# A change to a kernel

A Trainium2 kernel in raw Bass for eight cores. Each change is traced through the code before it is run; then its result is given, and at the end why.

## The inputs

From the reference program:

~~~python
D_MODEL = 1024
BATCH = 1
SEQ = 512
DEPTH = 1
DEC_BATCH = 1
DEC_SEQ = 32
PAST_LEN = 1024
CHUNK = 64
EPS = 1e-6
H_A = 8
Q_LORA = 384
KV_LORA = 256
NOPE = 64
ROPE = 32
V_A = 64
ROPE_THETA = 10000.0
Q_BLOCK = 128
MLA_SCALE = (NOPE + ROPE) ** -0.5
H_B = 8
DH_B = 64
BAND_PREV = 8
BAND = (BAND_PREV + 1) * CHUNK
WINDOW_B = BAND_PREV * CHUNK
REL_CLIP = 256
BAND_SCALE = DH_B ** -0.5
PEER_HEADS = 8
N_KEYS = 128
N_EXPERTS = N_KEYS * N_KEYS
D_KEY = 256
TOPK = 16
PEER_BLOCK = 128
PLE_DIM = 256
IN_SPLITS = (Q_LORA, KV_LORA, ROPE, H_B * DH_B, H_B * DH_B, H_B * DH_B, D_MODEL, D_MODEL)
IN_COLS = sum(IN_SPLITS)
kernel_name = "hybrid_mla_band_peer_stream_step"
_drawn_inputs = setup_inputs
def setup_inputs(seed: int = 0) -> dict:
    key = jax.random.key(seed)
    ks = iter(jax.random.split(key, 40))
    nrm = lambda shape, s=1.0: jax.random.normal(next(ks), shape, jnp.float32) * s
    gain = lambda shape: 1.0 + nrm(shape, 0.05)
    wb = min(WINDOW_B, PAST_LEN)
    return {
        "x_prompt": nrm((BATCH, SEQ, D_MODEL)),
        "x_sample": nrm((DEC_BATCH, DEC_SEQ, D_MODEL)),
        "cache_latent": nrm((DEPTH, DEC_BATCH, PAST_LEN, KV_LORA)),
        "cache_krope": nrm((DEPTH, DEC_BATCH, PAST_LEN, ROPE)),
        "cache_band_k": nrm((DEPTH, DEC_BATCH, wb, H_B, DH_B)),
        "cache_band_v": nrm((DEPTH, DEC_BATCH, wb, H_B, DH_B)),
        "p_prompt": nrm((DEPTH, BATCH, SEQ, PLE_DIM)),
        "p_sample": nrm((DEPTH, DEC_BATCH, DEC_SEQ, PLE_DIM)),
        "g_mix": gain((DEPTH, D_MODEL)),
        "w_in": nrm((DEPTH, D_MODEL, IN_COLS), D_MODEL ** -0.5),
        "g_q_lora": gain((DEPTH, Q_LORA)),
        "g_kv_lora": gain((DEPTH, KV_LORA)),
        "w_uq": nrm((DEPTH, Q_LORA, H_A * (NOPE + ROPE)), Q_LORA ** -0.5),
        "w_uk": nrm((DEPTH, KV_LORA, H_A, NOPE), KV_LORA ** -0.5),
        "w_uv": nrm((DEPTH, KV_LORA, H_A, V_A), KV_LORA ** -0.5),
        "rel_bias": nrm((DEPTH, H_B, 2 * REL_CLIP + 1), 0.1),
        "w_a_proj": nrm((DEPTH, H_A * V_A, D_MODEL), (H_A * V_A) ** -0.5),
        "w_b_proj": nrm((DEPTH, H_B * DH_B, D_MODEL), (H_B * DH_B) ** -0.5),
        "w_out": nrm((DEPTH, D_MODEL, D_MODEL), D_MODEL ** -0.5),
        "g_ffn": gain((DEPTH, D_MODEL)),
        "w_query": nrm((DEPTH, D_MODEL, PEER_HEADS * D_KEY), D_MODEL ** -0.5),
        "sub_keys": nrm((DEPTH, PEER_HEADS, 2, N_KEYS, D_KEY // 2), (D_KEY // 2) ** -0.5),
        "expert_u": nrm((DEPTH, N_EXPERTS, D_MODEL), D_MODEL ** -0.5),
        "expert_v": nrm((DEPTH, N_EXPERTS, D_MODEL), 0.5),
        "g_ple": gain((DEPTH, D_MODEL)),
        "w_ple_gate": nrm((DEPTH, D_MODEL, D_MODEL), D_MODEL ** -0.5),
        "w_ple_proj": nrm((DEPTH, PLE_DIM, D_MODEL), PLE_DIM ** -0.5),
        "g_final": gain((D_MODEL,)),
    }
def setup_inputs(seed=0):
    import zlib
    import numpy as np
    out = dict(_drawn_inputs(seed))
    spreads = {}
    factors = {'g_q_lora': 4.268, 'rel_bias': 3.13, 'g_ple': 6.317}
    for name, (base, spread) in spreads.items():
        noise = np.random.default_rng([zlib.crc32(name.encode()), seed]).standard_normal(out[name].shape)
        drawn = base * np.exp(spread * noise) if base else spread * noise
        out[name] = __import__('jax').numpy.asarray(drawn.astype(out[name].dtype))
    for name, factor in factors.items():
        out[name] = (out[name] * factor).astype(out[name].dtype)
    return out
~~~

## The kernel

This version passes the check below. Parts that the changes do not touch are left out, as marked.

~~~python
from contextlib import ExitStack
import numpy as np
import concourse.bass as bass
from concourse import mybir
F32 = mybir.dt.float32
F32R = mybir.dt.float32r
U32 = mybir.dt.uint32
ALU = mybir.AluOpType
ACT = mybir.ActivationFunctionType
AXX = mybir.AxisListType.X
AXXY = mybir.AxisListType.XY
CORES = 8
P = 128
D = 1024
KD = D // P
SEQ, SAMP, PAST = 512, 32, 1024
T = SEQ + SAMP
H2 = T // 2
CH = SEQ // CORES
OS = SAMP // CORES
R = CH + OS
OWN = SEQ - CH
QL, KVL, NOPE, ROPE = 384, 256, 64, 32
HEADS, PAIRS = 8, 4
# ... lines 25 to 30 left out
WIN = 512
# ... lines 32 to 38 left out
TT = 5
# ... lines 40 to 47 left out
PANELS = [("latent", 1), ("bk", 3), ("cq", 2), ("gate0", 4), ("up", 0), ("gate1", 1), ("bq", 2), ("gate2", 4), ("gate3", 1),
          ("bv", 0), ("mla_cache", 2), ("uv_bias", 4), ("band_cache", 3), ("a_proj", 1), ("b_proj", 0), ("out0", 2),
# ... lines 50 to 52 left out
USED = {"latent": [("lat_out", 5), ("squared", KD)], "cq": [("cq_out", 1)], "gate0": [("gate_out", 1)], "up": [("qlat_out", 4)],
        "gate1": [("gate_out", 2)], "bq": [("bq_out", 1)], "gate2": [("gate_out", 3)], "gate3": [("gate_out", 4)],
        "bk": [("bandK_out", 2 * PAIRS)], "bv": [("bandV_out", TT)], "mla_cache": [("sample_mixed", 1)],
# ... lines 56 to 59 left out
HALF = D // 2
GATE_PARTS = (slice(0, 352), slice(352, HALF))
# ... lines 62 to 71 left out
def schedule():
# ... lines 73 to 88 left out
    steps = both("query", 0) + [("rows", 0)] + both("score", 0) + both("repeat", 0) + [("norm", 0)]
# ... lines 90 to 95 left out
def rows_of(t):
    return P if t < TT - 1 else SAMP
# ... lines 98 to 100 left out
        last = nc.tensor.matmul(out, lhs, rhs, start=j == 0, stop=j == n - 1)
    return last
def layer(nc, d):
    with ExitStack() as outer:
        named = {}
        def S(name):
            if name not in named:
                named[name] = outer.enter_context(nc.semaphore(name))
            return named[name]
        def sb(c, name, shape, dtype=F32):
            return c.enter_context(nc.sbuf_tensor(name, shape, dtype))
        ps = outer.enter_context(nc.psum_tensor("banks", [P, 8, 512], F32))
# ... lines 113 to 121 left out
        with ExitStack() as c:
            h_low = sb(c, "h_low", [P, KD, T], F32R)
            with ExitStack() as first:
                rot = sb(first, "rot", [P, TT, 2 * ROPE])
                rope_k = sb(first, "rope_k", [P, TT, 2 * ROPE])
# ... lines 127 to 143 left out
            bandV = sb(c, "bandV", [P, TT, HEADS * 64])
            lat = sb(c, "lat", [P, TT, LATU])
            rcol = sb(c, "rcol", [P, 8])
# ... lines 147 to 150 left out
            kr4 = sb(c, "kr4", [P, TT, P])
# ... lines 152 to 181 left out
            h_high = sb(c, "h_high", [P, KD, T], F32R)
            w_high = sb(c, "w_high", [P, KD, 512], F32R)
        with ExitStack() as c:
            ple1 = sb(c, "ple1", [P, KD, HALF])
# ... lines 186 to 211 left out
            g_fin = sb(c, "g_fin", [R, D])
            g_fin2 = sb(c, "g_fin_halves", [P, HALF])
            y_sample = sb(c, "y_sample", [P, D])
            x = sb(c, "x_sample", [R, D])
            x2 = sb(c, "x_halves", [P, HALF])
            pT = sb(c, "pT", [P, 2, R])
# ... lines 218 to 223 stand in the diff
            spent = qT[:, :, :, :].rearrange("p j s r -> p (j s r)")
            value2 = hfT[:, :, :].rearrange("p c t -> p (c t)")[:, 0:HALF]
            hpT, gate2 = spent[:, 0:HALF].rearrange("p (c t) -> p c t", c=KD), spent[:, HALF:2 * HALF]
            square2, y2 = buf[:, 0, 0:HALF], gate2
            gate_sample = repS
        def slot_in(name):
# ... lines 230 to 237 left out
        mcT, mc = panel("mla_cache", NC, PAST), panel("mla_cache", PAST // P, KVL, 2048)
        uv = panel("uv_bias", NC, 512)
        bias = panel("uv_bias", PAIRS, SEQ, 1024)
        bcK, bcV = panel("band_cache", PAIRS, WIN), panel("band_cache", 4, 512, 2048)
        ple_gate = [panel("ple0", KD, HALF), ple1]
        steps = schedule()
# ... lines 244 to 249 stand in the diff
            return x_in[c // 2][:, c % 2, :]
        def squared(c):
            return square[:, c if c < 2 else 1 + (c - 1) % 3, :]
        B_AT = [(b, slice(j * R, (j + 1) * R)) for b, n in ((2, 4), (3, 2), (4, 2)) for j in range(n)]
        OUT_AT = [(b, slice(j * R, (j + 1) * R)) for b, n in ((6, 4), (7, 2), (0, 1), (1, 1)) for j in range(n)]
        def columns(bank, n, width=R):
            return ps[:, bank, 0:n * width].rearrange("p (m t) -> p m t", m=n)
        def halves(i):
            return slice(i * H2, (i + 1) * H2)
# ... lines 259 to 264 left out
        with nc.Block("layer") as block:
            @block.sync
            def _(sp):
                def load(tile, name, sem):
                    sp.dma_start(tile, d[name]).then_inc(S(sem), 16)
                def load_panel(name):
                    before = [n for n, s in PANELS if s == SLOT_OF[name]]
                    if name != before[0]:
                        for sem, value in USED[before[before.index(name) - 1]]:
                            sp.wait_ge(S(sem), value)
                    width = 3072 if name == "uv_bias" else d[name].shape[1]
                    sp.dma_start(ring[:, SLOT_OF[name], 0:width], d[name][:, 0:width]).then_inc(slot_in(name)[0], 16)
                def load_half(name, n):
                    cut = slice(SLOT // 2 * n, SLOT // 2 * (n + 1))
                    sem, value = HALVES[name][n]
                    sp.wait_ge(S(sem), value)
                    sp.dma_start(ring[:, SLOT_OF[name], cut], d[name][:, cut]).then_inc(slot_in(name)[0], 16)
                load(gain[:, :], "gains", "gain_in")
                latent_rows = d["latent"].rearrange("p (c n) -> p c n", c=KD)
                for i in range(4):
                    sp.dma_start(x_in[i], d["xT"][:, 2 * i:2 * i + 2, :]).then_inc(S(f"x_in{i}"), 16)
                    cut = slice(2 * i, 2 * i + 2)
                    sp.dma_start(latw[:, cut, :], latent_rows[:, cut, 0:LATU]).then_inc(S(f"x_in{i}"), 16)
                half = W_CUT * 512
                sp.dma_start(ring[:, SLOT_OF["bk"], 0:half], d["bk"][:, 0:half]).then_inc(S("bk_first_in"), 16)
                load(const[:, :], "consts", "const_in")
                sp.dma_start(ring[:, SLOT_OF["bk"], half:2 * half], d["bk"][:, half:2 * half]).then_inc(slot_in("bk")[0], 16)
                for name in ("cq", "gate0"):
                    load_panel(name)
                load(rope_k[:, :, :], "rope_k", "rope_in")
                load(rope_q[:, :], "rope_q", "rope_in")
                load(gkv[:, :], "gkv", "rope_in")
                sp.wait_ge(S("squared"), KD)
                sp.wait_ge(S("high_ready"), KD)
                sp.wait_ge(S("tail_ready"), KD)
                sp.wait_ge(S("low_ready"), KD)
                for name in ("up", "gate1", "bq"):
                    load_panel(name)
                load(krS[:, 0:PAST], "cache_krT", "tables_in")
                load(mask[:, :], "mask", "tables_in")
                sp.dma_start(xT[:, :, :], d["xT"][:, :, OWN:OWN + R]).then_inc(S("tables_in"), 16)
                for name in ("gate2", "gate3", "bv"):
                    load_panel(name)
                sp.wait_ge(S("pool_step"), 9)
                for a in range(4):
                    first = 3072 + BANDR * a
                    sp.dma_start(biasS[SR * a:SR * (a + 1), 0:BANDR], d["uv_bias"][0:SR, first:first + BANDR]).then_inc(S("bias_in"), 16)
                sp.dma_start(biasS[0:SR, BANDR:BANDR + SAMP], d["uv_bias"][0:SR, 3072 + WIN:3072 + BANDK]).then_inc(S("bias_in"), 16)
                sp.wait_ge(S("latent_ready"), TT)
                sp.dma_start(d["o_latent"][0:CH, :], lat[CH:P, 3, 0:KVL]).then_inc(S("own_out"), 16)
                sp.dma_start(d["o_latent"][CH:R, :], lat[0:OS, 4, 0:KVL]).then_inc(S("own_out"), 16)
                sp.wait_ge(S("krope_ready"), 1)
                sp.dma_start(d["o_krope"][0:CH, :], kr4[CH:P, 3, 0:ROPE]).then_inc(S("own_out"), 16)
                sp.dma_start(d["o_krope"][CH:R, :], kr4[0:OS, 4, 0:ROPE]).then_inc(S("own_out"), 16)
                sp.dma_start(d["o_kept"], d["band_kept"]).then_inc(S("results_out"), 16)
                for name in ("mla_cache", "uv_bias", "band_cache", "a_proj"):
                    load_panel(name)
# ... lines 322 to 337 stand in the diff
                load_panel("query1")
                load(g_fin[:, :], "g_fin", "last_in")
                load(pT[:, :, :], "pT", "last_in")
                load(g_fin2[:, :], "g_fin2", "last_in")
                for name in ("query2", "query3", "ple0"):
                    load_panel(name)
                sp.wait_ge(S("sample_y_ready"), 1)
                sp.dma_start(d["o_y"][sr, :], y_sample[sr, :]).then_inc(S("results_out"), 16)
                sp.wait_ge(S("y_ready"), 1)
                for n in range(2):
                    sp.dma_start(d["o_y"][0:CH, HALF * n:HALF * (n + 1)], y2[CH * n:CH * (n + 1), :]).then_inc(S("results_out"), 16)
                sp.wait_ge(S("results_out"), 64)
            @block.gpsimd
            def _(pool):
# ... lines 352 to 364 left out
                for c in range(KD):
                    pool.wait_ge(S(f"x_in{c // 2}"), 32)
                    nc.gpsimd.tensor_scalar(h_tail[:, c, :], x_of(c)[:, OWN:T], gain[:, G_MIX + c:G_MIX + c + 1], None, ALU.mult
                                            ).then_inc(S("tail_ready"), 1)
                for n, name in ((2, "bk"), (4, "bv")):
                    pool.wait_ge(S("high_ready"), KD + n)
                    if name == "bv":
                        pool.wait_ge(S("bandV_out"), 1)
                    nc.gpsimd.tensor_tensor(low(name)[:, POOL_CUT:KD, :], panel(name, KD, 512)[:, POOL_CUT:KD, :],
                                            w_high[:, POOL_CUT:KD, :].bitcast(F32), ALU.subtract).then_inc(S("tail_ready"), 1)
                pool.wait_ge(S("tables_in"), 16 * 3)
                pool.wait_ge(S("bandV_out"), TT)
# ... lines 377 to 405 left out
            def _(pe):
# ... lines 407 to 413 left out
                for c in range(KD):
                    pe.wait_ge(S("lat_high_ready" if c > 1 else "lat_first_ready"), max(1, c // 2))
                    pe.wait_ge(S("high_ready"), c + 1)
                    for t in range(TT - 1):
                        nc.tensor.matmul(ps[:, 2 + t, 0:LATU], h_high[:, c, t * P:(t + 1) * P], lat_high[:, c, :],
                                         start=c == 0, stop=False)
                    pe.wait_ge(S("low_ready"), c + 1)
                    for t in range(TT - 1):
                        nc.tensor.matmul(ps[:, 2 + t, 0:LATU], h_low[:, c, t * P:(t + 1) * P], lat_high[:, c, :],
                                         start=False, stop=False)
                    pe.wait_ge(S("lat_low_ready"), c // 2 + 1)
                    for t in range(TT - 1):
                        last = nc.tensor.matmul(ps[:, 2 + t, 0:LATU], h_high[:, c, t * P:(t + 1) * P], lat_low[:, c, :],
# ... lines 427 to 429 left out
                pe.wait_ge(S("tail_ready"), KD)
# ... lines 431 to 437 left out
                for j, first, (t0, m) in [(i, 0, (i * P, P)) for i in range(TT - 1)] + [(TT - 1, 32 * a, (SEQ, SAMP)) for a in range(4)]:
# ... lines 439 to 444 left out
                def two_tiles(bank, at, w, col, rows, start, stop):
                    for n in range(2):
                        last = nc.tensor.matmul(ps[64 * n:64 * n + 64, bank, at], w[:, col + 64 * n:col + 64 * n + 64], rows,
                                                start=start, stop=stop)
                    return last
                def column_out(bank, w, rows, m, first=0):
                    for c in range(rows.shape[1]):
                        last = two_tiles(bank, slice(m * R, (m + 1) * R), w[:, c, :], first + m * P, rows[:, c, :],
                                         c == 0, c == rows.shape[1] - 1)
                    return last
                def columns_out(bank, w, rows, n, first=0):
                    for m in range(n):
                        last = column_out(bank, w, rows, m, first)
                    return last
                def band_keys(i, n):
                    b, half = i // 2, i % 2
                    out, f, t = ps[:, 1 - half, 0:H2], slice(b * P, (b + 1) * P), halves(half)
                    if n == 0:
                        if i == 0:
                            pe.wait_ge(S("high_ready"), KD + 2)
                        if i == 1:
                            pe.wait_ge(S("rooted"), 2)
                        if i >= 2:
                            pe.wait_ge(S("bandK_in"), i - 1)
                        for c in range(KD):
                            nc.tensor.matmul(out, w_high[:, c, f], h_high[:, c, t], start=c == 0, stop=False)
                    if n == 1:
                        for c in range(KD):
                            nc.tensor.matmul(out, w_high[:, c, f], h_low[:, c, t], start=False, stop=False)
                    if n == 2:
                        for c in range(KD):
                            if i == 0 and c in (0, W_CUT):
                                pe.wait_ge(S("low_ready"), KD + (1 if c == 0 else 2))
                            if i == 0 and c == POOL_CUT:
                                pe.wait_ge(S("tail_ready"), KD + 1)
                            last = nc.tensor.matmul(out, low("bk")[:, c, f], h_high[:, c, t], start=False, stop=c == KD - 1)
                        last.then_inc(S("bandK_out"), 1)
                def keys_beside(i, bank, w, rows, n, between=None):
                    for m in range(n):
# ... lines 484 to 487 left out
                        if m == 0:
                            yield
                        last = column_out(bank, w, rows, m)
                    yield last
                def gate_beside(i, gate, bank, between=None):
                    by = keys_beside(i, bank, panel(f"gate{gate}", KD, 512), hn, 4, between)
# ... lines 494 to 516 stand in the diff
                    w = panel("bv", KD, 512)
                    for c in range(KD):
                        for a in range(4):
                            last = nc.tensor.matmul(ps[32 * a:32 * a + SAMP, 1, 0:P], h_tail[:, c, SEQ - OWN:T - OWN],
                                                    w[:, c, a * P:(a + 1) * P], start=c == 0, stop=c == KD - 1)
                    last.then_inc(S("bandV_out"), 1)
                for n in range(3):
# ... lines 524 to 534 left out
                pe.wait_ge(S("lat_in"), TT)
# ... lines 536 to 552 left out
                for f in range(NC):
                    for j in range(PAIRS):
                        for hh in range(2):
                            r = slice(64 * hh, 64 * hh + 64)
# ... lines 557 to 565 left out
                pe.wait_ge(S("latent_ready"), TT)
# ... lines 567 to 603 left out
                def turn_prob(j, bank):
                    for b in range(4):
                        last = turned(ps[:, bank, b * P:(b + 1) * P], prob[:, j, b * P:(b + 1) * P], P)
                    last.then_inc(S("prob_turned"), 1)
# ... lines 608 to 625 left out
                for j in range(PAIRS):
                    two = slice(2 * j, 2 * j + 2)
                    for f in range(NC):
                        nc.tensor.matmul(ps[:, MLA_BANK[j], :], qlP[:, f, two, :].rearrange("p h t -> p (h t)"), cT[:, f, :],
                                         start=f == 0, stop=False)
                for j in range(PAIRS):
                    r = slice(ROPE * j, ROPE * (j + 1))
# ... lines 633 to 639 stand in the diff
                for n in range(2):
                    for a in range(4):
                        nc.tensor.matmul(ps[32 * a:32 * a + SR, 3, 0:KVL], probTS[0][:, 2 * a + n, :], mc[:, 2 * a + n, :],
# ... lines 643 to 649 stand in the diff
                for p in range(PAIRS):
                    for a in range(4):
                        nc.tensor.matmul(ps[32 * a:32 * a + SR, 7, 0:BANDR], qbS[:, SR * p:SR * (p + 1)],
# ... lines 653 to 678 stand in the diff
                    if j == 2:
                        pe.wait_ge(S("sample_weighed"), 2)
                    if j == 3:
                        pe.wait_ge(S("oS_in"), 1)
                    for hh in range(2):
                        r = slice(64 * hh, 64 * hh + 64)
                        last = nc.tensor.matmul(ps[r, j, :], qbT[r, j, :], bandK[r, j, 0:SEQ], start=True, stop=True)
# ... lines 686 to 689 left out
                pe.wait_ge(S("probT_even_in"), 2)
                pe.wait_ge(S("probT_odd_in"), 2)
# ... lines 692 to 696 left out
                for j in range(2):
                    pe.wait_ge(S("band_ready"), j + 1)
                    pe.wait_ge(S("biased"), 4 + j)
                    turn_prob(j, 2 + j)
# ... lines 701 to 703 left out
                for hd in range(HEADS):
                    r = slice(64 * (hd % 2), 64 * (hd % 2) + 64)
# ... lines 706 to 708 left out
                for j in range(2, PAIRS):
                    pe.wait_ge(S("band_ready"), j + 1)
                    pe.wait_ge(S(("probT_even_in", "probT_odd_in")[j % 2]), 3)
                    turn_prob(j, 2 + j % 2)
                pe.wait_ge(S("oS_in"), 2)
                pe.wait_ge(S("probT_even_in"), 4)
                pe.wait_ge(S("probT_odd_in"), 4)
                for hd in range(HEADS):
                    r = slice(64 * (hd % 2), 64 * (hd % 2) + 64)
                    last = accumulate(nc, ps[r, 7, (hd // 2) * CH:(hd // 2 + 1) * CH],
                                      [(bandV[:, b, hd * 64:(hd + 1) * 64], probT[:, b, hd * CH:(hd + 1) * CH]) for b in range(4)])
# ... lines 720 to 750 left out
                def rows_in(sample):
                    if not sample:
                        pe.wait_ge(S("x_ready"), 4)
                    for c in range(KD // 2):
                        for n in range(2):
                            if sample:
                                out, rows = ps[sr, 4 + n, c * P:(c + 1) * P], xT[:, 4 * n + c, CH:R]
                            else:
                                out, rows = ps[64 * n:64 * n + 64, 0, c * P:(c + 1) * P], xT[:, 4 * n + c, 0:CH]
                            nc.tensor.matmul(out, rows, const[:, C_IDENT:C_IDENT + P], start=c == 0, stop=False)
# ... lines 761 to 782 left out
                def query_of(j):
# ... lines 784 to 787 left out
                    for m in range(4):
                        for c in range(KD):
                            if j == 0 and m == 0:
                                pe.wait_ge(S("hfT_in"), c + 1)
                            last = two_tiles(2 + j % 2, slice(m * R, (m + 1) * R), w[:, c, :], m * P, hfT[:, c, :],
                                             c == 0, c == KD - 1)
                    last.then_inc(S("query_out"), 1)
                def scores(u):
                    if u == 0:
                        pe.wait_ge(S("ffn_in"), 16)
                    if u >= 2:
                        pe.wait_ge(S("score_in"), u - 1)
                    if u != SAMPLE_UNIT:
                        j = pair_of(u)
                        pe.wait_ge(S("qT_in"), j + 1)
                        for hh in range(2):
                            r = slice(64 * hh, 64 * hh + 64)
                            for s in range(2):
                                last = nc.tensor.matmul(ps[r, 6 + u % 2, s * NK:(s + 1) * NK],
                                                        qT[:, j, s, r], keys[:, 2 * (2 * j + hh) + s, :],
                                                        start=True, stop=True)
                    else:
                        pe.wait_ge(S("qTS_in"), PAIRS)
                        for s in range(2):
                            last = accumulate(nc, ps[0:SR, 6 + u % 2, s * NK:(s + 1) * NK],
                                              [(qTS[:, s, SR * hd:SR * (hd + 1)], keys[:, 2 * hd + s, :]) for hd in range(HEADS)])
                    last.then_inc(S("route_scored"), 1)
                def value():
                    pe.wait_ge(S("last_in"), 16 * 5)
                    pe.wait_ge(S("ffn_rooted"), 1)
                    for c in range(2):
                        for n in range(2):
                            last = nc.tensor.matmul(ps[64 * n:64 * n + 64, 1, :], pT[:, c, 0:CH], ple_proj[:, c, HALF * n:HALF * (n + 1)],
                                                    start=c == 0, stop=c == 1)
                    last.then_inc(S("ple_value_out"), 1)
                def sample_step(j):
                    if j == 1:
# ... lines 825 to 831 left out
                        for c in range(2):
                            for a in range(4):
                                last = nc.tensor.matmul(ps[32 * a:32 * a + OS, 1, 0:2 * P], pT[:, c, sr],
                                                        ple_proj[:, c, 2 * P * a:2 * P * (a + 1)], start=c == 0, stop=c == 1)
# ... lines 836 to 848 left out
                for step in steps:
# ... lines 850 to 853 left out
                    elif step[0] == "rows":
# ... lines 855 to 882 left out
                    if len(items) - SPLIT - KEEP_UP < i <= len(items) - SPLIT:
                        for n in range(2):
                            nc.tensor.matmul(ps[:, 5, :], const[:, C_IDENT:C_IDENT + P], ple_proj[:, n, 0:HALF], start=True, stop=True)
# ... lines 886 to 908 left out
            def _(act):
                def copy(out, src, sem, scale=1.0):
                    nc.scalar.activation(out, src, ACT.Copy, scale=scale).then_inc(S(sem), 1)
# ... lines 912 to 927 left out
                for i in range(4):
                    act.wait_ge(S(f"x_in{i}"), 32)
                    for c in (2 * i, 2 * i + 1):
                        nc.scalar.activation(h_high[:, c, :], x_of(c), ACT.Copy, scale=gain[:, G_MIX + c:G_MIX + c + 1]
                                             ).then_inc(S("high_ready"), 1)
# ... lines 933 to 939 left out
                for cut in (slice(0, W_CUT), slice(W_CUT, KD)):
                    act.wait_ge(*((S("bk_first_in"), 16) if cut.start == 0 else slot_in("bk")))
                    nc.scalar.activation(w_high[:, cut, :], panel("bk", KD, 512)[:, cut, :], ACT.Copy).then_inc(S("high_ready"), 1)
# ... lines 943 to 945 left out
                root(rcol[:, 0:TT], ps[:, 7, 300:300 + TT], D, "rooted")
                act.wait_ge(S("pool_step"), 1)
                act.wait_ge(S("inverted"), 1)
                for t in range(TT):
                    act.wait_ge(S("lat_out"), t + 1)
                    n = rows_of(t)
                    if t < TT - 1:
                        copy(lat[:, t, :], ps[:, 2 + t, 0:LATU], "lat_in", rcol[:, t:t + 1])
                    else:
                        for a in range(4):
                            r = slice(32 * a, 32 * a + SAMP)
                            part = nc.scalar.activation(lat[0:SAMP, t, LATQ * a:LATQ * (a + 1)], ps[r, 2 + t, 0:LATQ], ACT.Copy,
                                                        scale=rcol[r, t:t + 1])
# ... lines 959 to 968 left out
                copy(rope_t[:, :, :], columns(6, 2), "rope_turned")
# ... lines 970 to 975 left out
                copy(qnT[:, :, :], columns(3, PAIRS), "qnT_in")
                sigmoid(1, 5)
                for i in (0, 2):
                    act.wait_ge(S("qlat_out"), i + 1)
                    for tile, cols, sem in ((qlP, slice(0, CH), "qlP_in"), (qlS, slice(CH, R), "qlS_in")):
                        copy(tile[:, i // 2].rearrange("p (a h) t -> p h a t", h=2)[:, i % 2],
                             columns((6, 7, 2, 3)[i], 4)[:, :, cols], sem)
                act.wait_ge(S("bq_out"), 1)
                copy(qbT[:, :, :], columns(4, PAIRS)[:, :, 0:CH], "qbT_in", BAND_SCALE)
                for f in range(NC):
                    act.wait_ge(S("c_turned"), f + 1)
                    copy(cT[:, f, :], ps[:, 5 + f, :], "cT_in")
                act.wait_ge(S("c_turned"), 4)
                copy(krT[:, :], ps[:, 2, :], "cT_in")
                sigmoid(2, 3)
                act.wait_ge(*slot_in("bv"))
                act.wait_ge(S("bandK_out"), 2 * PAIRS)
                for cut in (slice(0, W_CUT), slice(W_CUT, KD)):
# ... lines 994 to 1002 stand in the diff
                for a in range(4):
                    copy(bandV[0:SAMP, TT - 1, a * P:(a + 1) * P], quarter[32 * a:32 * a + SAMP, :], "bandV_in")
                act.wait_ge(S("sample_peaked"), 1)
                nc.scalar.activation(probS[:, :], ps[:, 3, 0:MLAR + SAMP], ACT.Exp, bias=merge[:, 0, 1:2], scale=MLA_SCALE,
                                     accum_out=merge[:, 0, 2:3]).then_inc(S("mla_exp"), 1)
                for j in range(PAIRS):
                    act.wait_ge(S("mla_peaked"), j + 1)
                    nc.scalar.activation(prob[:, j, :], prob[:, j, :], ACT.Exp, bias=small[:, 24 + j:25 + j], scale=MLA_SCALE,
                                         accum_out=small[:, 32 + j:33 + j]).then_inc(S("mla_exp"), 1)
# ... lines 1012 to 1026 stand in the diff
                even_in(0)
                even_in(2)
                def band_softmax(j):
                    act.wait_ge(S("band_peaked"), j + 1)
                    nc.scalar.activation(prob[:, j, :], prob[:, j, :], ACT.Exp, bias=small[:, 24 + j:25 + j],
                                         accum_out=small[:, 32 + j:33 + j]).then_inc(S("band_exp"), 1)
                for j in range(2):
                    band_softmax(j)
                for f in range(NC):
                    act.wait_ge(S("o_out"), f + 1)
                    copy(oL[:, f, :, 0:CH], ps[:, 4 + f, :].rearrange("p (h t) -> p h t", h=HEADS), "oL_in")
# ... lines 1038 to 1040 left out
                copy(probT[:, :, 0:P], ps[:, 2, :].rearrange("p (b r) -> p b r", b=4), "probT_even_in")
                act.wait_ge(S("oA_out"), 1)
                copy(oAT[:, :, :], columns(5, PAIRS), "oAT_in")
                act.wait_ge(S("prob_turned"), PAIRS + 3)
                copy(probT[:, :, 2 * P:3 * P], ps[:, 2, :].rearrange("p (b r) -> p b r", b=4), "probT_even_in")
                act.wait_ge(S("oB_out"), 1)
                copy(oBT[:, :, 0:CH], columns(7, PAIRS, CH), "oB_in")
                fetch_table(ACT.Sqrt, 0)
                def sample_step(j):
# ... lines 1050 to 1056 left out
                    if j == 5:
                        act.wait_ge(S("sample_inverted"), 4)
                        act.wait_ge(S("sample_gate_out"), 1)
                        for a in range(4):
                            r = slice(32 * a, 32 * a + OS)
# ... lines 1062 to 1067 left out
                for step in steps:
                    j = step[1]
                    if step[0] == "query_copy":
                        act.wait_ge(S("query_out"), j + 1)
                        by_head = ps[:, 2 + j % 2, 0:4 * R].rearrange("p (h s t) -> p h s t", h=2, s=2)
                        copy(qT[:, j, :, :].rearrange("p s (h t) -> p h s t", h=2), by_head[:, :, :, 0:CH], "qT_in")
                        act.wait_ge(S("pool_step"), 11)
                        copy(qTS[:, :, 72 * j:72 * j + 72].rearrange("p s (h x) -> p h s x", x=36)[:, :, :, 0:OS],
                             by_head[:, :, :, CH:R], "qTS_in")
                    elif step[0] == "score_copy":
# ... lines 1078 to 1081 left out
                        copy(score[0:n, :, :], ps[0:n, 6 + j % 2, 0:2 * NK].rearrange("p (s k) -> p s k", s=2), "score_in")
# ... lines 1083 to 1086 left out
                    elif step[0] == "repeat_copy":
                        act.wait_ge(S("rep_out"), j + 1)
                        copy((rep, repS)[j][:, :].rearrange("p (n m) -> p n m", n=2), ps[:, 4:6, :], "rep_in")
                    elif step[0] == "value_copy":
                        act.wait_ge(S("ple_value_out"), 1)
                        copy(value2[:, :], ps[:, 1, :], "ple_value_in")
# ... lines 1093 to 1107 left out
                for n in range(2):
                    cols = slice(HALF // 2 * n, HALF // 2 * (n + 1))
# ... lines 1110 to 1125 left out
            def _(dve):
# ... lines 1127 to 1142 left out
                for c in range(KD):
                    dve.wait_ge(S("high_ready"), c + 1)
                    nc.vector.scalar_tensor_tensor(h_low[:, c, :], x_of(c), gain[:, G_MIX + c:G_MIX + c + 1],
                                                   h_high[:, c, :].bitcast(F32), ALU.mult, ALU.subtract
                                                   ).then_inc(S("low_ready"), 1)
# ... lines 1148 to 1154 left out
                def values_low(name, n):
                    if name == "bv":
                        dve.wait_ge(S("bandV_out"), 1)
                    for m, cut in enumerate((slice(0, W_CUT), slice(W_CUT, POOL_CUT))):
                        dve.wait_ge(S("high_ready"), KD + n + m)
                        tensor_tensor(low(name)[:, cut, :], panel(name, KD, 512)[:, cut, :], w_high[:, cut, :].bitcast(F32),
                                      ALU.subtract).then_inc(S("low_ready"), 1)
                def band_key(i):
                    dve.wait_ge(S("bandK_out"), i + 1)
                    tensor_tensor(bandK[:, i // 2, halves(i % 2)], ps[:, 1 - i % 2, 0:H2], rstd[:, i % 2, :], ALU.mult
                                  ).then_inc(S("bandK_in"), 1)
                values_low("bk", 1)
                dve.wait_ge(S("rooted"), 3)
                nc.vector.reciprocal(rcol[:, 0:TT], rcol[:, 0:TT]).then_inc(S("inverted"), 1)
                nc.vector.reciprocal(rstd[:, 1, :], rstd[:, 1, :]).then_inc(S("inverted"), 1)
                dve.wait_ge(S("inverted"), 2)
                dve.wait_ge(S("tail_ready"), KD)
# ... lines 1172 to 1181 left out
                for t in range(TT):
# ... lines 1183 to 1195 left out
                tensor_tensor(kr4[:, :, :].rearrange("p t (a r) -> p t a r", a=4),
                              rot[:, :, 0:ROPE].unsqueeze(2).to_broadcast([P, TT, 4, ROPE]),
                              rot[:, :, ROPE:2 * ROPE].unsqueeze(2).to_broadcast([P, TT, 4, ROPE]), ALU.add
# ... lines 1199 to 1215 left out
                for i in (1, 3):
                    dve.wait_ge(S("qlat_out"), i + 1)
                    for tile, cols, sem in ((qlP, slice(0, CH), "qlP_in"), (qlS, slice(CH, R), "qlS_in")):
# ... lines 1219 to 1223 left out
                for hh in range(2):
                    r = slice(64 * hh, 64 * hh + 64)
                    tensor_scalar(qbS[r, :].rearrange("p (a x) -> p a x", x=40)[:, :, OS * hh:OS * (hh + 1)],
                                  ps[r, 4, 0:PAIRS * R].rearrange("p (a t) -> p a t", a=PAIRS)[:, :, CH:R], BAND_SCALE, None, ALU.mult
                                  ).then_inc(S("qbS_in"), 1)
                dve.wait_ge(S("c_turned"), 3)
                dve.wait_ge(S("tables_in"), 16 * 3)
                tensor_copy(cTs[:, :, :], columns(7, NC, SAMP)).then_inc(S("cTs_in"), 1)
# ... lines 1232 to 1238 stand in the diff
                after()
                done(tensor_copy(same_row[:, SR:P].rearrange("p (a r) -> p a r", a=3),
                                 same_row[:, 0:SR].unsqueeze(1).to_broadcast([P, 3, SR])))
                def latent_peak(j):
                    dve.wait_ge(S("scored"), j + 2)
                    done(tensor_tensor(prob[:, j, :], ps[:, (5, 6, 7, 2)[j], :], mask[:, :], ALU.add))
# ... lines 1245 to 1247 left out
                    tensor_scalar(small[:, 24 + j:25 + j], small[:, 48 + j:49 + j], MLA_SCALE, None, ALU.mult
                                  ).then_inc(S("mla_peaked"), 1)
# ... lines 1250 to 1271 left out
                done(nc.vector.tensor_reduce(merge[:, 0, 0:1], ps[:, 3, 0:MLAR + SAMP], AXX, ALU.max, negate=True))
                after()
                tensor_scalar(merge[:, 0, 1:2], merge[:, 0, 0:1], MLA_SCALE, None, ALU.mult).then_inc(S("sample_peaked"), 1)
                for j in range(PAIRS):
                    latent_peak(j)
                dve.wait_ge(S("probS_turned"), 1)
# ... lines 1278 to 1283 stand in the diff
                peaks_apart(0, 4)
                dve.wait_ge(S("band_scored"), 1)
                dve.wait_ge(S("bias_in"), 16 * 5)
                tensor_tensor(probS[:, 0:BANDR + SAMP], ps[:, 7, 0:BANDR + SAMP], biasS[:, :], ALU.add).then_inc(S("biased"), 1)
                dve.wait_ge(S("biased"), 1)
                done(nc.vector.tensor_reduce(merge[:, 1, 0:1], probS[:, 0:BANDR + SAMP], AXX, ALU.max, negate=True))
# ... lines 1290 to 1302 left out
                def odd_in(j):
                    dve.wait_ge(S("prob_turned"), j + 1)
                    tensor_copy(probT[:, :, j * P:(j + 1) * P], ps[:, 6, :].rearrange("p (b r) -> p b r", b=4)
                                ).then_inc(S("probT_odd_in"), 1)
# ... lines 1307 to 1332 left out
                def band_odd_in(j):
                    dve.wait_ge(S("prob_turned"), PAIRS + j + 1)
                    tensor_copy(probT[:, :, j * P:(j + 1) * P], ps[:, 3, :].rearrange("p (b r) -> p b r", b=4)
                                ).then_inc(S("probT_odd_in"), 1)
# ... lines 1337 to 1342 left out
                for hh in range(2):
                    r = slice(64 * hh, 64 * hh + 64)
# ... lines 1345 to 1350 left out
                for n, (first, end) in enumerate(((0, 4), (4, 6), (6, KD))):
                    rows = slice(first, end)
                    dve.wait_ge(S("b_out"), n + 1)
                    done(tensor_tensor(gateT[:, 1, rows, :], gateT[:, 1, rows, :], columns((2, 3, 4)[n], end - first), ALU.mult))
                    after()
                    tensor_tensor(mergedT[:, rows, :], gateT[:, 0, rows, :], gateT[:, 1, rows, :], ALU.add).then_inc(S("merged"), 1)
# ... lines 1357 to 1362 left out
                for n, (first, end) in enumerate(((0, 4), (4, 6), (6, 7), (7, KD))):
                    rows = slice(first, end)
                    tensor_tensor(xT[:, rows, :], xT[:, rows, :], columns((6, 7, 0, 1)[n], end - first), ALU.add
# ... lines 1366 to 1384 left out
                def eight(first):
                    ks = slice(first, first + 8)
# ... lines 1387 to 1432 left out
                def route(u):
                    n = routed_rows(u)
                    r = slice(0, n)
# ... lines 1436 to 1498 left out
                def sample_step(j):
                    if j == 0:
                        dve.wait_ge(S("expert_used"), items.index((SAMPLE_UNIT + 1, 0)))
                        for n in range(2):
                            cols = slice(HALF * n, HALF * (n + 1))
# ... lines 1504 to 1512 left out
                    if j == 6:
                        dve.wait_ge(S("sample_value_out"), 1)
                        for a in range(4):
                            cols = slice(2 * P * a, 2 * P * (a + 1))
# ... lines 1517 to 1520 left out
                        for n in range(2):
                            cols = slice(HALF * n, HALF * (n + 1))
                            tensor_tensor(x[sr, cols], x[sr, cols], gate_sample[sr, cols], ALU.add).then_inc(S("sample_added"), 1)
                    if j == 8:
# ... lines 1525 to 1527 left out
                        dve.wait_ge(S("last_in"), 16 * 5)
# ... lines 1529 to 1564 left out
                for k in range(4):
                    cols = slice(P * k, P * (k + 1))
# ... lines 1567 to 1597 left out
def kernel(**inputs):
# ... lines 1599 to 1612 left out
    for n, j in (("bq", 3), ("bk", 4), ("bv", 5)):
# ... lines 1614 to 1624 left out
    for i in range(2):
        cols = slice(512 * i, 512 * i + 512)
        every[f"out{i}"], every[f"ple{i}"] = tiled(v["w_out"][0][:, cols]), tiled(v["w_ple_gate"][0][:, cols])
    every["ple1"] = every["ple1"].reshape(P, KD, HALF)
    for i in range(4):
        every[f"query{i}"] = tiled(v["w_query"][0][:, 512 * i:512 * i + 512])
    every["ple_proj"] = tiled(v["w_ple_proj"][0]).reshape(P, 2, D)
    every["keys"] = v["sub_keys"][0].transpose(3, 0, 1, 2).reshape(P, 2 * HEADS, NK)
    every["uv"] = np.concatenate([v["expert_u"][0], v["expert_v"][0]], 1)
    bk, bv = v["cache_band_k"][0, 0].reshape(WIN, 512), v["cache_band_v"][0, 0].reshape(WIN, 512)
    every["band_cache"] = np.concatenate([tiled(np.ascontiguousarray(bk.T)), tiled(bv)], 1)
# ... lines 1636 to 1660 left out
    kept = np.concatenate([bk[SAMP:], bv[SAMP:]])
    maps = []
    for core in range(CORES):
# ... lines 1664 to 1666 left out
        rows = np.concatenate([own, ownS])
        m = dict(every)
        m["xT"] = x_all[order].T.reshape(KD, P, T).transpose(1, 0, 2)
        m["x_own"] = x_all[rows]
        m["pT"] = p_all[rows].T.reshape(2, P, R).transpose(1, 0, 2)
# ... lines 1672 to 1674 left out
        turned = np.zeros((TT * P, 2 * ROPE), np.float32)
        turned[:T] = table[order]
        m["rope_k"] = turned.reshape(TT, P, 2 * ROPE).transpose(1, 0, 2)
        m["rope_q"] = table[rows]
# ... lines 1679 to 1710 left out
~~~

## The check

Each version is built for the chip and then run in the instruction-level simulator with its race detector on. The run must end, and the outputs must be finite and agree with the reference within bounds. A version can fail by a data race, a semaphore race, a deadlock, NaN or inf, wrong values, a read of memory that it has not written, or a refusal by the build. The simulator fills memory that was never written with NaN and refuses most reads of bytes that still belong to an earlier tile.

## Change 1, to the kernel above

~~~diff
--- before.py
+++ after.py
@@ -218,6 +218,7 @@
             buf = sb(c, "expert_rows", [P, BUFS, 2 * D])
             rep = sb(c, "hf_rep", [P, D])
             repS = sb(c, "hf_repS", [P, D])
+            sb(c, "spare_columns", [P, 24])
             keys = sb(c, "keys", [P, 2 * HEADS, NK])
             ple_proj = sb(c, "ple_proj", [P, 2, D])
             spread = y_sample[:, :].rearrange("p (c t) -> p c t", c=KD)
@@ -244,6 +245,7 @@
         items = [s[1:] for s in steps if s[0] == "pick"]
         sr = slice(CH, R)
         W_CUT, POOL_CUT = KD // 2, KD - 2
+        V_BANK, V_ORDER = (0, 1, 5, 6), (2, 3, 0, 1)
         def low(name):
             return ring_low[:, SLOT_OF[name], 0:KD * 512].rearrange("p (k n) -> p k n", k=KD)
         def x_of(c):
@@ -322,16 +324,20 @@
                 sp.wait_ge(S("bandK_in"), 2 * PAIRS)
                 sp.dma_start(d["o_bk"], bandK[:, :, OWN:OWN + R]).then_inc(S("own_out"), 16)
                 load_half("out0", 0)
+                sp.wait_ge(S("home_spent"), 1)
+                load(ple1[:, :, :], "ple1", "last_in")
                 load_half("out0", 1)
                 load_half("out1", 0)
+                sp.wait_ge(S("home_spent"), 2)
+                sp.wait_ge(S("tail_ready"), KD + 2)
+                sp.wait_ge(S("low_ready"), KD + 4)
+                load(keys[:, :, :], "keys", "ffn_in")
+                load(ple_proj[:, :, :], "ple_proj", "last_in")
                 load_panel("b_proj")
                 sp.wait_ge(S("bandV_in"), TT + 3)
                 sp.dma_start(d["o_bv"][0:CH, :], bandV[CH:P, 3, :]).then_inc(S("own_out"), 16)
                 sp.dma_start(d["o_bv"][CH:R, :], bandV[0:OS, 4, :]).then_inc(S("own_out"), 16)
                 load_half("out1", 1)
-                load(keys[:, :, :], "keys", "ffn_in")
-                load(ple1[:, :, :], "ple1", "last_in")
-                load(ple_proj[:, :, :], "ple_proj", "last_in")
                 load_panel("query0")
                 sp.wait_ge(S("prob_turned"), 2 * PAIRS)
                 sp.wait_ge(S("own_out"), 16 * 7)
@@ -494,23 +500,30 @@
                     next(by)
                     await_panel(f"gate{gate}")
                     next(by).then_inc(S("gate_out"), 1)
-                def band_values(t):
-                    rows, out = slice(t * P, (t + 1) * P), ps[:, t % 2, :]
-                    pe.wait_ge(S("bandV_in"), 4 + max(0, t - 1))
-                    if t == 0:
-                        pe.wait_ge(S("bandK_in"), 2 * PAIRS)
-                        pe.wait_ge(S("high_ready"), KD + 4)
-                    for c in range(KD):
-                        nc.tensor.matmul(out, h_high[:, c, rows], w_high[:, c, :], start=c == 0, stop=False)
-                    for c in range(KD):
-                        nc.tensor.matmul(out, h_low[:, c, rows], w_high[:, c, :], start=False, stop=False)
-                    for c in range(KD):
-                        if t == 0 and c in (0, W_CUT):
-                            pe.wait_ge(S("low_ready"), KD + (3 if c == 0 else 4))
-                        if t == 0 and c == POOL_CUT:
-                            pe.wait_ge(S("tail_ready"), KD + 2)
-                        last = nc.tensor.matmul(out, h_high[:, c, rows], low("bv")[:, c, :], start=False, stop=c == KD - 1)
-                    last.then_inc(S("bandV_out"), 1)
+                def band_values(n, t):
+                    rows, out = slice(t * P, (t + 1) * P), ps[:, V_BANK[t], :]
+                    if n == 0:
+                        if t == 0:
+                            pe.wait_ge(S("bandV_in"), 4)
+                            pe.wait_ge(S("bandK_in"), 2 * PAIRS)
+                            pe.wait_ge(S("high_ready"), KD + 4)
+                        if t >= 2:
+                            pe.wait_ge(S("mla_peaked"), t - 1)
+                        for c in range(KD):
+                            last = nc.tensor.matmul(out, h_low[:, c, rows], w_high[:, c, :], start=c == 0, stop=False)
+                    if n == 1:
+                        for c in range(KD):
+                            last = nc.tensor.matmul(out, h_high[:, c, rows], w_high[:, c, :], start=False, stop=False)
+                    if n < 2 and t == TT - 2:
+                        last.then_inc(S("home_spent"), 1)
+                    if n == 2:
+                        for c in range(KD):
+                            if t == V_ORDER[0] and c in (0, W_CUT):
+                                pe.wait_ge(S("low_ready"), KD + (3 if c == 0 else 4))
+                            if t == V_ORDER[0] and c == POOL_CUT:
+                                pe.wait_ge(S("tail_ready"), KD + 2)
+                            last = nc.tensor.matmul(out, h_high[:, c, rows], low("bv")[:, c, :], start=False, stop=c == KD - 1)
+                        last.then_inc(S("bandV_out"), 1)
                 def sample_values():
                     await_panel("bv")
                     pe.wait_ge(S("bandK_in"), 2 * PAIRS - 1)
@@ -633,7 +646,8 @@
                     nc.tensor.matmul(ps[:, MLA_BANK[j], :], qrP[r, :, :].rearrange("p h t -> p (h t)"), krT[r, :],
                                      start=False, stop=True).then_inc(S("scored"), 1)
                 turn_sample(3, 2, MLAR, "mla_exp")
-                band_values(0)
+                for t in range(TT - 1):
+                    band_values(0, t)
                 pe.wait_ge(S("gate_in"), 4)
                 join_step(0, 0, 4)
                 pe.wait_ge(S("probTS_in"), 1)
@@ -643,7 +657,8 @@
                                          start=n == 0, stop=n == 1 and a > 0)
                 nc.tensor.matmul(ps[0:SR, 3, 0:KVL], probTS[0][0:SAMP, KB - 1, :], lat[0:SAMP, 4, 0:KVL], start=False, stop=True
                                  ).then_inc(S("sample_mixed"), 1)
-                band_values(1)
+                for t in range(2):
+                    band_values(1, t)
                 join_step(0, 1, 4)
                 await_panel("band_cache")
                 pe.wait_ge(S("mla_peaked"), 3)
@@ -653,26 +668,28 @@
                                          bcK[:, p, BANDR * a:BANDR * (a + 1)], start=p == 0, stop=p == PAIRS - 1)
                 accumulate(nc, ps[0:SR, 7, BANDR:BANDR + SAMP], [(qbS[:, SR * p:SR * (p + 1)], bandK[:, p, SEQ:T]) for p in range(PAIRS)])
                 no_new_keys(7, BANDR).then_inc(S("band_scored"), 1)
-                band_values(2)
+                for t in range(2, 4):
+                    band_values(1, t)
                 join_step(0, 2, 4)
                 pe.wait_ge(S("mla_peaked"), 4)
                 join_step(1, 0, 2)
-                band_values(3)
+                for t in V_ORDER[:2]:
+                    band_values(2, t)
                 join_step(1, 1, 2)
                 turn_sample(7, 1, BANDR, "band_exp")
-                for j in range(2):
-                    pe.wait_ge(S("mla_ready"), j + 1)
-                    turn_prob(j, 5 + j)
+                for t in V_ORDER[2:]:
+                    band_values(2, t)
                 join_step(1, 2, 2)
                 pe.wait_ge(S("probTS_in"), 2)
-                pe.wait_ge(S("bandV_in"), 4)
                 for a in range(4):
                     nc.tensor.matmul(ps[32 * a:32 * a + SR, 7, :], probTS[1][:, a, :], bcV[:, a, :], start=True, stop=a > 0)
                 nc.tensor.matmul(ps[0:SR, 7, :], probTS[1][0:SAMP, 4, :], bandV[0:SAMP, 4, :], start=False, stop=True
                                  ).then_inc(S("sample_mixed"), 1)
-                for j in range(2, PAIRS):
+                pe.wait_ge(S("bandV_in"), 4 + 2)
+                for j in range(PAIRS):
                     pe.wait_ge(S("mla_ready"), j + 1)
-                    pe.wait_ge(S(("probT_even_in", "probT_odd_in")[j % 2]), 1)
+                    if j >= 2:
+                        pe.wait_ge(S(("probT_even_in", "probT_odd_in")[j % 2]), 1)
                     turn_prob(j, 5 + j % 2)
                 pe.wait_ge(S("bandV_in"), TT + 3)
                 for j in range(PAIRS):
@@ -994,9 +1011,10 @@
                     nc.scalar.activation(w_high[:, cut, :], panel("bv", KD, 512)[:, cut, :], ACT.Copy).then_inc(S("high_ready"), 1)
                 sigmoid(3, 4)
                 fetch_table(ACT.Exp, 0)
-                def values_in(t):
-                    act.wait_ge(S("bandV_out"), t + 2)
-                    copy(bandV[:, t, :], ps[:, t % 2, :], "bandV_in", rcol[:, t:t + 1])
+                def values_in(n):
+                    act.wait_ge(S("bandV_out"), n + 2)
+                    t = V_ORDER[n]
+                    copy(bandV[:, t, :], ps[:, V_BANK[t], :], "bandV_in", rcol[:, t:t + 1])
                 act.wait_ge(S("bandV_out"), 1)
                 copy_step(quarter[:, :], ps[:, 1, 0:P], rcol[:, TT - 1:TT])
                 after()
@@ -1012,15 +1030,15 @@
                 def range_weight(n, scale):
                     act.wait_ge(S("peak_apart"), n + 1)
                     nc.scalar.activation(merge[:, n, 4:5], merge[:, n, 3:4], ACT.Exp, scale=scale).then_inc(S("range_weight"), 1)
-                values_in(0)
-                values_in(1)
                 range_weight(0, MLA_SCALE)
                 act.wait_ge(S("sample_peaked"), 2)
                 nc.scalar.activation(probS[:, 0:BANDR + SAMP], probS[:, 0:BANDR + SAMP], ACT.Exp, bias=merge[:, 1, 0:1],
                                      accum_out=merge[:, 1, 2:3]).then_inc(S("band_exp"), 1)
+                values_in(0)
+                values_in(1)
+                range_weight(1, 1.0)
                 values_in(2)
                 values_in(3)
-                range_weight(1, 1.0)
                 def even_in(j):
                     act.wait_ge(S("prob_turned"), j + 1)
                     copy(probT[:, :, j * P:(j + 1) * P], ps[:, 5, :].rearrange("p (b r) -> p b r", b=4), "probT_even_in")
@@ -1232,7 +1250,6 @@
                 tensor_copy(krS[:, PAST:MLAK], ps[:, 7, NC * SAMP:(NC + 1) * SAMP]).then_inc(S("cTs_in"), 1)
                 band_key(6)
                 band_key(7)
-                values_low("bv", 3)
                 dve.wait_ge(S("const_in"), 16)
                 done(nc.vector.tensor_reduce(same_row[:, 0:SR], const[:, C_IDENT:C_IDENT + P].rearrange("p (a r) -> p r a", a=4),
                                              AXX, ALU.add))
@@ -1278,6 +1295,7 @@
                 tensor_copy(probTS[0][:, 0:KB - 1, :].rearrange("p (a k) r -> p k a r", k=2),
                             ps[:, 3, 0:2 * P].rearrange("p (k a r) -> p k a r", k=2, a=4))
                 tensor_copy(probTS[0][0:SAMP, KB - 1, :], ps[0:SAMP, 3, MLAR:MLAR + SR]).then_inc(S("probTS_in"), 1)
+                values_low("bv", 3)
                 join_peaks(0, 4)
                 for j in range(PAIRS):
                     scale(j, prob[:, j, :], "mla")
~~~

### Trace

1. Hunks in order:
   - `spare_columns`, [P, 24] F32, goes before `keys` and `ple_proj` and shifts them by 96 bytes.
   - New constants are `V_BANK = (0, 1, 5, 6)` and `V_ORDER = (2, 3, 0, 1)`.
   - On SP, `ple1` moves up behind `home_spent` 1. `keys` and `ple_proj` move up behind `home_spent` 2, `tail_ready` KD+2 and `low_ready` KD+4.
   - On PE, `band_values` becomes three passes over banks 0, 1, 5, 6. It uses `mla_peaked`, `home_spent` and `bandV_out`.
   - The PE call sites are redistributed. The first two `turn_prob` calls move behind the band sample mix, and the wait `bandV_in` 4 becomes 4+2.
   - On ACT, `values_in(n)` follows `V_ORDER`. `range_weight(0)` and the band `Exp` precede it, and `range_weight(1)` sits between the two pairs.
   - On DVE, `values_low("bv", 3)` moves from after `band_key(7)` to after the `probTS[0]` copies.

2. Does the `ple1` load overwrite live data? `h_low` is the first tensor of its stack, 8·544·4 = 17,408 bytes. `ple1` is the first tensor of the next stack, 8·512·4 = 16,384 bytes, at the same base. It therefore lies wholly inside `h_low`. Printed PE readers of `h_low` are the latent loop, `band_keys` n=1 and `band_values` n=0. The last is t=3, whose final matmul carries `home_spent` +1 (`n < 2 and t == TT - 2`, TT-2 = 3). The Trainium skill's TensorE page says matmuls complete in program order, so value 1 covers all four tiles. The DVE writes of `h_low` are behind SP's earlier `low_ready` KD. This access closes.

3. Do `keys` and `ple_proj` overwrite live data? `keys` is 16·128·4 = 8,192 bytes and `ple_proj` is 2·1024·4 = 8,192, together 16,384. `w_high` is 8·512·4 = 16,384. The sizes match exactly, so the 96-byte spacer reads as the shift that puts the pair over `w_high`. Most of the intervening allocations (in lines 127 to 181 and 186 to 211) are left out, so the absolute offsets cannot be formed. If the pair reached back into `h_high`, pass 2 would still be reading it. What the printed lines show is that the waits list exactly the readers of `w_high`: PE passes 0 and 1 through `home_spent` 2, GpSimd's subtraction through `tail_ready` KD+2, and DVE's two cuts through `low_ready` KD+4. ACT's writes are earlier than those readers. Pass 2 reads only `h_high` and `low("bv")`. No space total can be formed either; the stack that holds `keys` and `ple_proj` grows by 96 bytes.

4. Counts of those semaphores. `low_ready` gets KD from `h_low`, 2 from "bk" and 2 from "bv", total KD+4. `tail_ready` gets KD, 1 and 1. `home_spent` gets exactly 2. The wait values are full totals, so they agree.

5. PSUM for pass 0:
   - t=0, bank 0: waits `bandV_in` 4, `bandK_in` 8 and `high_ready` KD+4. The last `band_key` reads of banks 0 and 1 are done by `bandK_in` 8.
   - t=1, bank 1: the `quarter` copy reads bank 1 before the four sample copies that raise `bandV_in` to 4. The t=0 wait already covers it.
   - t=2, bank 5: waits `mla_peaked` 1. `latent_peak(0)` reads bank 5 before that increment.
   - t=3, bank 6: waits `mla_peaked` 2, after `latent_peak(1)`.

   Could DVE be stuck before those peaks? `latent_peak` needs only `scored`, issued by PE before the sample turn, and all four peaks precede DVE's `probS_turned` wait. It closes.

6. Do the open accumulations survive? `first_mm` clears a whole bank over the quadrants written, by the Trainium skill's PSUM page. Between pass 0 and pass 2 PE writes bank 3 (sample mix), bank 7 (band sample scores and its turn), bank 4 (`join_step(0, ...)`) and bank 2 (`join_step(1, ...)`, after `mla_peaked` 4), taking the last argument as the bank. None is 0, 1, 5 or 6. The two `turn_prob` calls that would have hit banks 5 and 6 are moved after pass 2. Each tile has one start, n=0 c=0, and one stop, n=2 c=7. The three products are the same terms in another order, so values stay within float rounding.

7. Bank hand-over after pass 2. `bandV_out` is 1 from the sample values, then 2, 3, 4, 5 for tiles 2, 3, 0, 1. `values_in(0)` waits 2 and reads bank 5 into tile 2. `values_in(1)` waits 3, bank 6, tile 3. `values_in(2)` waits 4, bank 0, tile 0. `values_in(3)` waits 5, bank 1, tile 1. `bandV_in` then goes 4, 5, 6, 7, 8. PE's 4+2 = 6 means banks 5 and 6 are read, which is what `turn_prob(0, 5)` and `turn_prob(1, 6)` need. For j=2, 3 the `probT_*_in` 1 waits remain. Band scores into banks 0 and 1 come after `bandV_in` TT+3 = 8. The `bandV[0:SAMP, 4]` read lost its own wait of 4, but `band_values(0, 0)` waited for 4 earlier on the same queue.

8. Slot 0 of the ring. `low("bv")` is written after `bandV_out` 1, once `sample_values` has read the panel. Pass 2 waits `low_ready` KD+3 at c=0, KD+4 at c=4 and `tail_ready` KD+2 at c=6, on its first tile, t=2. The other tiles follow on the same queue. `b_proj` takes slot 0 after `bandV_out` 5, which is now tile 1's final pass. That closes.

9. Does SP's wait create a cycle? `home_spent` 2 needs PE to pass `gate_in` 4, `probTS_in` 1 and `band_cache`. The panels are loaded before the new waits. `probTS_in` 1 is raised by DVE before the moved `values_low`. The bias rows are loaded earlier. `out0` and `out1` halves wait on the left-out `HALVES`; their order on SP is unchanged. If `out1` half 0 waits for `band_scored`, PE gives it before `band_values(1, 2)`. If `out0` half 1 waits for `sample_mixed` 1, that too is earlier. Nothing PE needs before `home_spent` 2 stands behind it on SP in the printed lines.

10. DVE and ACT order. The moved `values_low` waits for `high_ready` KD+3 and KD+4, produced by ACT before its sample copies, so no new cycle arises. ACT's `range_weight(0)` needs `peak_apart` 1, reached through bank 4 joins that PE issues without needing a `values_in`. The band `Exp` needs `sample_peaked` 2, which follows `band_scored`. Then `values_in(0)` and `(1)` need pass 2 of tiles 2 and 3, before PE's wait for `band_exp`. `range_weight(1)` comes next. PE reaches its last join without needing a `values_in`, since all four banks are distinct.

11. The moved `turn_prob(0)` and `(1)` now follow `join_step(1, 2, 2)`, `probTS_in` 2 and the mix. Would DVE wait for `prob_turned` 2 in `odd_in(1)` before producing those? `odd_in` is defined at line 1303. Lines 1290 to 1302 and 1307 onward are left out. The printed definition comes only after the band peak work has begun, and ACT likewise has `range_weight(1)` before `even_in(0)`. No cycle is shown.

12. DMA semaphore order. `last_in` still receives `ple1`, `ple_proj`, `g_fin`, `pT`, `g_fin2`, and the printed waits ask for all 16·5. `ffn_in` gets `keys` alone among the printed loads, with wait 16. `own_out` totals are unaffected.

13. Weighing: no printed line gives a certain fault. The riskiest new access is the early `keys` and `ple_proj` load beside `h_high`, which pass 2 still reads. It is supported by the exact 16,384-byte match with `w_high` and by the wait `sp.wait_ge(S("home_spent"), 2)` with its two companions, while the absolute offset stays unseen. A misplacement there would be a data race. The hidden DVE order of step 11 is the lesser risk. The forecast is a pass.

Verdict before the run: it passes the check (chance of passing: 79 in 100).

### Result

The version passed the check. It also gave the right result on a Trainium2 chip.

## Why change 1 passed

A near version failed with a data race:

~~~text
RaceCondition: Single-core race (core 0)
WRITE(ple_proj) without proper synchronization with prior op READ(w_high) which is Pool instruction #24, but this WRITE is only synchronized with Pool instructions through #23. The current op is SDMA packets on HWDGE queue of SP (qSPDynamicHW) engines 0,1,2,3,4,5,6,7,8,9,10,11,12,13,14,15 (#46 on engine 0).
Prior Instruction I-187 :  PL TensorTensor wait:S[bandV_out]>=1 out=[dt.float32r@ring_low_set+3072:[[20480, 128], [1, 1024]]] in=[dt.float32@ring_set+3072:[[20480, 128], [1, 1024]], dt.float32@w_high_set+3072:[[4096, 128], [1, 1024]]] op=AluOpType.subtract  update:S[tail_ready]++1
[cut]
~~~

From that version to this one:

~~~diff
--- before.py
+++ after.py
@@ -330,4 +330,6 @@
                 load_half("out1", 0)
                 sp.wait_ge(S("home_spent"), 2)
+                sp.wait_ge(S("tail_ready"), KD + 2)
+                sp.wait_ge(S("low_ready"), KD + 4)
                 load(keys[:, :, :], "keys", "ffn_in")
                 load(ple_proj[:, :, :], "ple_proj", "last_in")
~~~

The weak point is the early load of `keys` and `ple_proj` over space that `w_high` still uses. `home_spent` 2 is raised by PE after passes 0 and 1, and neither waits for the subtractions that build `low("bv")`. Only pass 2 waits for those. `home_spent` 2 therefore shows that PE has finished reading `w_high`, but the printed waits of the two passes do not make it cover the reads by Pool or DVE. Whether PE's left-out join steps order it after DVE's subtractions cannot be told from the printed lines.

The near version had only that wait. The message names the pair: the SP queue's WRITE of `ple_proj` against Pool #24 (I-187), which reads `w_high` at offset 3072 for 1024 elements. That is `POOL_CUT:KD`, chunks 6 and 7 of 512. SP was ordered with Pool only through #23. I-187 updates `tail_ready`, and `sp.wait_ge(S("tail_ready"), KD + 2)` is its full total, so it orders the write after that read. `sp.wait_ge(S("low_ready"), KD + 4)` does the same for DVE's chunks 0 to 5; a version with only that line missing was not run.

Before the change the loads stood behind `bandV_in` TT + 3, which follows the matmuls that had waited for both subtractions. The deciding rule, that a reused buffer needs waits that cover the reads of every engine that reads it, rests on the code and the message. The Trainium skill's overview agrees that engines meet only through semaphores.

The trace in hindsight. The forecast was right. Step 3 decided it: it listed PE through `home_spent`, GpSimd through `tail_ready` and DVE through `low_ready` as the readers of `w_high`, and step 4 showed both added waits to be full totals. Step 3 left the absolute offsets open; the near run's message confirms that `ple_proj` overlaps chunks 6 and 7 of `w_high`, and the pass shows no race with `h_high` in the simulator. Steps 6, 9, 10 and 11 rested partly on left-out lines: the bank argument of `join_step`, the entries of `HALVES`, and the DVE order around `odd_in`. The pass settles that neither a deadlock nor a wrong value arises there. The correct chip run is separate evidence.

To carry over. When a load is moved earlier into space that another buffer still occupies, list every engine that reads the old buffer and check that the issuing queue waits for each one's last read. A count raised by one engine covers the others only if that engine had waited for them, itself or through another engine that had.
